# A change to a kernel

A Trainium2 kernel in raw Bass. Each change is traced through the code before it is run; then its result is given, and at the end why.

## The inputs

From the reference program:

~~~python
D_MODEL = 1024
BATCH = 1
SEQ = 512
DEPTH = 1
N_HEADS = 8
HEAD_DIM = 64
ATTN_WIDTH = N_HEADS * HEAD_DIM
MOBA_BLOCK = 256
MOBA_TOPK = 3
Q_CHUNK = 128
POOL_WINDOWS = (2, 4, 8, 16)
N_POOL_GROUPS = len(POOL_WINDOWS)
POOL_WIDTH = D_MODEL // 2
POOL_GROUP_IN = POOL_WIDTH // N_POOL_GROUPS
POOL_GROUP_OUT = D_MODEL // N_POOL_GROUPS
N_BRANCHES = 2
IN_PROJ_WIDTH = 3 * ATTN_WIDTH + POOL_WIDTH + N_BRANCHES * D_MODEL
N_EXPERT_GROUPS = 4
EXPERTS_PER_GROUP = 8
N_EXPERTS = N_EXPERT_GROUPS * EXPERTS_PER_GROUP
TOP_K_INNER = 2
EXPERT_HIDDEN = 256
N_ADA = 6
EPS = 1e-6
kernel_name = "hybrid_moba_pool_hiermoe_adaln"
_drawn_inputs = setup_inputs
def setup_inputs(seed: int = 0) -> dict:
    key = jax.random.key(seed)
    ks = jax.random.split(key, 24)
    f32 = jnp.float32
    L, D = DEPTH, D_MODEL
    def nrm(k, shape, s):
        return jax.random.normal(k, shape, f32) * s
    return {
        "x": nrm(ks[0], (BATCH, SEQ, D), 1.0),
        "c": nrm(ks[1], (BATCH, D), 1.0),
        "w_ada": nrm(ks[2], (L, D, N_ADA * D), 0.5 * D ** -0.5),
        "b_ada": nrm(ks[3], (L, N_ADA * D), 0.01),
        "norm1": 1.0 + nrm(ks[4], (L, D), 0.05),
        "w_in": nrm(ks[5], (L, D, IN_PROJ_WIDTH), D ** -0.5),
        "q_norm": 1.0 + nrm(ks[6], (L, HEAD_DIM), 0.05),
        "k_norm": 1.0 + nrm(ks[7], (L, HEAD_DIM), 0.05),
        "w_attn_up": nrm(ks[8], (L, ATTN_WIDTH, D), ATTN_WIDTH ** -0.5),
        "w_pool": nrm(ks[9], (L, N_POOL_GROUPS, POOL_GROUP_IN, POOL_GROUP_OUT), POOL_GROUP_IN ** -0.5),
        "pool_scale": 1.0 + nrm(ks[10], (L, D), 0.1),
        "w_out": nrm(ks[11], (L, D, D), D ** -0.5),
        "norm2": 1.0 + nrm(ks[12], (L, D), 0.05),
        "w_router_g": nrm(ks[13], (L, D, N_EXPERT_GROUPS), D ** -0.5),
        "b_router_g": nrm(ks[14], (L, N_EXPERT_GROUPS), 0.01),
        "w_router_e": nrm(ks[15], (L, D, N_EXPERTS), D ** -0.5),
        "b_router_e": nrm(ks[16], (L, N_EXPERTS), 0.01),
        "w1": nrm(ks[17], (L, N_EXPERT_GROUPS, EXPERTS_PER_GROUP, D, EXPERT_HIDDEN), D ** -0.5),
        "w3": nrm(ks[18], (L, N_EXPERT_GROUPS, EXPERTS_PER_GROUP, D, EXPERT_HIDDEN), D ** -0.5),
        "w2": nrm(ks[19], (L, N_EXPERT_GROUPS, EXPERTS_PER_GROUP, EXPERT_HIDDEN, D), EXPERT_HIDDEN ** -0.5),
    }
def setup_inputs(seed=0):
    import zlib
    import numpy as np
    out = dict(_drawn_inputs(seed))
    spreads = {}
    factors = {'b_ada': 4.5,
     'norm1': 5.324,
     'q_norm': 8.0,
     'k_norm': 8.0,
     'pool_scale': 3.319,
     'norm2': 3.939,
     'b_router_g': 8.0,
     'b_router_e': 8.0}
    for name, (base, spread) in spreads.items():
        noise = np.random.default_rng([zlib.crc32(name.encode()), seed]).standard_normal(out[name].shape)
        drawn = base * np.exp(spread * noise) if base else spread * noise
        out[name] = __import__('jax').numpy.asarray(drawn.astype(out[name].dtype))
    for name, factor in factors.items():
        out[name] = (out[name] * factor).astype(out[name].dtype)
    return out
~~~

## The kernel

This version passes the check below. Parts that the changes do not touch are left out, as marked.

~~~python
from contextlib import ExitStack
# ... lines 2 to 7 stand in the diff
ACT = mybir.ActivationFunctionType
AX = mybir.AxisListType
P = 128
T, D = 512, 1024
TT, KT = T // P, D // P
HEADS, HD = 8, 64
AW = HEADS * HD
HP = AW // P
PW = D // 2
WINDOWS = (2, 4, 8, 16)
NG, EPG = 4, 8
E = NG * EPG
# ... lines 20 to 23 left out
MAXB = 2 * T // SLOTS
# ... lines 25 to 31 left out
def hybrid_trunk(nc, x, c, w_ada, b_ada, norm1, w_in, q_norm, k_norm, w_attn_up, w_pool, pool_scale, w_out,
# ... lines 33 to 41 left out
    w3_v = w3.rearrange("l g e (p k) f -> (l g e) p (k f)", k=KT)
    w2_v = w2.rearrange("l g e (p k) n -> (l g e) p (k n)", k=FT)
    xn2_d = nc.dram_tensor("xn2_scratch", (T, D), F32).ap()
    y_d = nc.dram_tensor("y_scratch", (2 * T, D), F32).ap()
    ctx = ExitStack()
    with ctx:
        def sb(name, shape, dt=F32):
            return ctx.enter_context(nc.sbuf_tensor(name, shape, dt))
        def sem(name):
# ... lines 51 to 60 stand in the diff
        acc = sb("acc", [P, 2, D])
        probs = sb("probs", [P, 2, 2, CH])
        ident = sb("ident", [P, P])
        ones = sb("ones", [P, P])
        identb = sb("identb", [P, P], BF16)
        maskb = sb("maskb", [P, P], BF16)
        lowb = sb("lowb", [P, P], BF16)
        onesb = sb("onesb", [P, P], BF16)
        fold = sb("fold", [P, SLOTS])
        wr = sb("wr", [P, KT, NG + E])
        br = sb("br", [1, NG + E])
        cols = sb("cols", [P, 12, KT])
# ... lines 73 to 76 left out
        cth = cols[:, 10, :]
# ... lines 78 to 80 left out
        ss = sb("ss", [P, 2, 2, 8])
        nhalf = sb("nhalf", [P, 8])
        tokc = sb("tokc", [P, TT, 2], BF16)
        gidx = sb("gidx", [P, PAIRS], I32)
        sidx = sb("sidx", [P, PAIRS], I32)
        slotv = sb("slotv", [P, PAIRS, 4])
        iotas = sb("iotas", [P, 128])
        xtab = sb("xtab", [P, MAXB + 1], I32)
        cw = sb("cw", [P, 2, TT])
# ... lines 90 to 95 stand in the diff
                n *= s
            v = base[:, start:start + n]
            names = "abcd"[:len(shape)]
            if len(shape) == 1:
                return v
            return v.rearrange(f"p ({' '.join(names)}) -> p {' '.join(names)}", **dict(zip(names[1:], shape[1:])))
        AR = arena[:, :]
        OU = late[:, 0:8192]
        MG = late[:, 8192:12288]
        mergedT = MG.rearrange("p (k t) -> p k t", k=KT)
        slot = [carve(AR, 0, 4096), OU[:, 0:4096], OU[:, 4096:8192], carve(AR, 4096, 4096)]
        qT = carve(AR, 8192, HP, T)
        kT = carve(AR, 10240, HP, T)
        vt = carve(AR, 12288, TT, AW)
        pT = carve(AR, 14336, 4, T)
        attnT = carve(AR, 16384, HP, T)
        sg = carve(AR, 18432, KT, T)
# ... lines 113 to 119 left out
        xn2 = hT[:, :, :].rearrange("p a b -> p (a b)").rearrange("p (t d) -> p t d", t=TT)
# ... lines 121 to 123 left out
        HT = hT[:, :, :].rearrange("p a b -> p (a b)")
# ... lines 125 to 159 left out
        em, eq1, maskf, rm = (work(TT, E) for _ in range(4))
        maskm, oh2b = (work(TT * E // 2).bitcast(BF16).rearrange("p (t e) -> p t e", t=TT) for _ in range(2))
        tok1, tokg = (work(PAIRS) for _ in range(2))
        work = worker(route[:, :], ROUTE)
        oh1, oh2, rk = (work(TT, E) for _ in range(3))
        cnt = work(E)
        nx = [work(E) for _ in range(3)]
        xsum = st[:, 0:2 * MAXB].rearrange("p (h b) -> p h b", h=2)
        posf = work(2, TT)
# ... lines 169 to 184 stand in the diff
        c_loaded = sem("c_loaded")
        c_silu = sem("c_silu")
        small_loaded = sem("small_loaded")
        late_loaded = sem("late_loaded")
        cact_ready = sem("cact_ready")
        silu_ready = sem("silu_ready")
        sidx_ready = sem("sidx_ready")
        g_bias_loaded = sem("g_bias_loaded")
        consts_ready = sem("consts_ready")
        pool_link = sem("pool_link")
        chain = sem("chain")
        x_sq = sem("x_sq")
        x_var = sem("x_var")
        x_rstd = sem("x_rstd")
        xn_ready = sem("xn_ready")
        xT_ready = sem("xT_ready")
        hT_dve = sem("hT_dve")
        hT_act = sem("hT_act")
        ada_used = sem("ada_used")
        ada_rows_done = sem("ada_rows_done")
# ... lines 205 to 210 stand in the diff
        qk_sq = sem("qk_sq")
        qk_var = sem("qk_var")
        qk_rstd = sem("qk_rstd")
        qkT_ready = sem("qkT_ready")
        qkT_drained = sem("qkT_drained")
        pooled = sem("pooled")
        scores_ready = sem("scores_ready")
        negmax_ready = sem("negmax_ready")
        probs_raw = sem("probs_raw")
# ... lines 220 to 295 left out
                step(n, 0)
            with eng.Fori(1, TURNS - 1) as turn:
                for j in range(RING):
                    step(HEAD + j, turn)
            if before_last:
                before_last()
            for n in range(E - RING, E):
                step(n, 0)
        def reached(n, turn, m):
# ... lines 305 to 316 stand in the diff
            else:
                eng.wait_ge(unit_drained_act, u - U_V + 1)
        @block.sync
        def _(sp):
            sp.dma_start(cols[:, C_, :], c.rearrange("b (p k) -> (b p) k", k=KT)).then_inc(c_loaded, 16)
            for n, k in enumerate(CHUNKS):
                if n == 1:
# ... lines 324 to 349 stand in the diff
                sp.dma_start(w13[s][:, 1].rearrange("p k f -> p (k f)"), w3_v[e]).then_inc(w13_loaded[s], 16)
            def load2(e, s):
                sp.dma_start(w2s[s].rearrange("p k n -> p (k n)"), w2_v[e]).then_inc(w2_loaded[s], 16)
            def load_pair(n, turn):
                e = n + turn * RING
                for j in range(2):
                    sp.wait_ge(ab_done, e + (j + 1 - RING))
                    load13(e + j, (n + j) % RING)
                sp.wait_ge(y_done, turn * (RING // 2) + (n // 2 + 1 - RING // 2))
                for j in range(2):
                    load2(e + j, (n + j) % RING)
            for e in range(RING):
                if e == 4:
                    sp.wait_ge(yo_done, 2 * TT)
                load13(e, e)
                if e == 5:
                    sp.wait_ge(idx_psum, 2)
# ... lines 367 to 369 left out
            with sp.Fori(1, TURNS) as turn:
                for j in range(0, RING, 2):
                    load_pair(HEAD + j, turn)
            def overflow(b):
                e = sp.value_load(xtab[0:1, bass.ds(b, 1)], min_val=0, max_val=E - 1)
                for src, dst in ((w1_v, w13[0][:, 0].rearrange("p k f -> p (k f)")),
                                 (w3_v, w13[0][:, 1].rearrange("p k f -> p (k f)")),
                                 (w2_v, w2s[0].rearrange("p k n -> p (k n)"))):
                    sp.dma_start(dst, src[bass.ds(e, 1)].rearrange("o p n -> (o p) n")).then_inc(x_loaded_w, 16)
                sp.wait_ge(x_y, b + 1)
                sp.sem_inc(x_turns, 1)
            sp.wait_ge(y_done, PAIRS)
            overflow_blocks(sp, overflow)
            for i in range(3):
                sp.wait_ge(y_stored[i], 16 * len(range(i, PAIRS, 3)))
            sp.wait_ge(overflow_done, 1)
            for t in range(TT):
                sp.dma_start(yg[:, t].rearrange("p j d -> p (j d)"),
                             y_d[2 * P * t:2 * P * (t + 1), :].rearrange("(p j) d -> p (j d)", j=2)
                             ).then_inc(yg_loaded[t], 16)
            for t in range(TT):
                sp.wait_ge(out_ready, t + 1)
                sp.dma_start(out_v[t], xs[:, t, :]).then_inc(out_stored, 16)
            sp.wait_ge(out_stored, 16 * TT)
        @block.tensor
# ... lines 395 to 401 stand in the diff
                                               xn[:, t, k:D:KT], ident[:, :])
# ... lines 403 to 411 stand in the diff
                m = P * (u % 4)
# ... lines 413 to 422 stand in the diff
                pe.wait_ge(unit_drained_dve, u + 1)
                if u >= 2:
                    pe.wait_ge(qkT_drained, u - 1)
                for j in range(HP):
                    last = nc.tensor.transpose(bank[:, 4 + u % 2, P * j:P * (j + 1)],
                                               qn[:, u % 2, P * j:P * (j + 1)], ident[:, :])
                last.then_inc(qkT_ready, 1)
            def scores(a):
                j, qt = a // TT, a % TT
# ... lines 432 to 436 left out
                for h in range(2):
                    r = slice(HD * h, HD * (h + 1))
                    mm(bank[:, 2 + h, 0:n], qT[r, j, P * qt:P * (qt + 1)], kT[r, j, 0:n], start=True, stop=True)
                for h in range(2):
                    last = mm(bank[:, 2 + h, P * qt:n], identb[:, :], maskb[:, :], start=False, stop=True,
# ... lines 442 to 453 left out
            def pv(a):
# ... lines 455 to 461 left out
                for kt in range(qt + 1):
                    for h in range(2):
                        last = mm(bank[HD * h:HD * (h + 1), 6, q], vt[:, kt, P * j + HD * h:P * j + HD * (h + 1)],
                                  PT[:, a % 2, h, kt, :], start=kt == 0, stop=kt == qt)
                last.then_inc(attn_ready, 1)
            def side(*k):
                n = side_no[k]
                b = side_bank(n)
                if n > FIRST_A + 1:
                    pe.wait_ge(side_drained, n - 1)
                elif n == FIRST_A + 1:
                    pe.wait_ge(attn_drained, STEPS)
                elif n > 0:
                    pe.wait_ge(side_drained, n)
                if k[0] in ("g1", "g2"):
                    pe.wait_ge(ada_used, 2 if k[0] == "g1" else 8)
                    last = mm(bank[:, b, :], ones[:, :], acc[:, k[0] == "g2", CH * k[1]:CH * (k[1] + 1)],
                              start=True, stop=True)
                elif k[0] == "B":
                    m = k[1]
                    pe.wait_ge(pooled, m // 2 + 1)
                    if m == 0:
                        pe.wait_ge(late_loaded, 16 * LATE)
                    last = mm(bank[:, b, :], pw[:, m // 2, P * (m % 2):P * (m % 2) + P], pT[:, m // 2, :],
                              start=True, stop=True)
                elif k[0] == "cols":
                    pe.wait_ge(ada_used, 6)
                    for v in range(2):
                        for kk in range(KT):
                            last = mm(bank[:, b, 8 * v + kk:8 * v + kk + 1], acc[:, v, kk:D:KT], ones[:, 0:1],
                                      start=True, stop=True)
                else:
                    m = k[1]
                    if m == 0:
# ... lines 496 to 502 stand in the diff
                last.then_inc(side_done, 1)
            def ada_rows(v, part_half):
                n = 2 * v + part_half
                pe.wait_ge(slot_loaded[n], 16)
                w = slot[n].rearrange("p (k n) -> p k n", k=4)
                for kk in range(4):
                    k = 4 * part_half + kk
                    for h in range(2):
                        r = 32 * (2 * v + h)
                        last = mm(bank[r:r + 1, 7, :], cols[:, C_, k:k + 1], w[:, kk, CH * h:CH * (h + 1)],
                                  start=k == 0, stop=k == KT - 1, tile_position=(0, r))
                last.then_inc(ada_rows_done, 1)
            def ada_columns(v):
                pe.wait_ge(ada_rows_out, 2 * v + 2)
                for h in range(2):
                    r = 32 * (2 * v + h)
                    for m in range(KT):
                        last = mm(bank[SLOTS * h:SLOTS * (h + 1), 6, 8 * v + m:8 * v + m + 1],
# ... lines 521 to 538 left out
            for u in range(UNITS):
                a = u - U_P
                if 0 <= a < STEPS:
                    scores(a)
                unit_half(u, 0)
                if 1 <= u <= 8:
                    qk_transposes(u - 1)
                if 0 <= a - 1 < STEPS:
                    prob_transposes(a - 1)
# ... lines 548 to 561 stand in the diff
                n = 2 * t + h
                if n >= 2:
# ... lines 564 to 570 stand in the diff
                last.then_inc(yo_done, 1)
            def h2_transposes(t):
                pe.wait_ge(xn2_ready, t + 1)
                if t >= 2:
                    pe.wait_ge(h2T_dve, t - 1)
                    pe.wait_ge(h2T_act, t - 1)
                for k in range(KT):
                    last = nc.tensor.transpose(bank[:, 2 + 2 * (t % 2) + k % 2, P * (k // 2):P * (k // 2 + 1)],
                                               xn2[:, t, k:D:KT], ident[:, :])
                last.then_inc(h2T_psum, 1)
            def router(t):
# ... lines 582 to 584 left out
                for k in range(KT):
                    mm(o, h2T[:, t % 2, k, :], wr[:, k, :], start=k == 0, stop=False)
                mm(o, ones[0:1, :], br[:, :], start=False, stop=True).then_inc(logits_ready, 1)
            pe.wait_ge(side_drained, len(SIDE))
# ... lines 589 to 599 left out
            for t in range(TT):
                for s in range(t):
                    mm(bank[:, 7, 32 * t:32 * (t + 1)], onesb[:, :], maskv[:, s, :], start=s == 0, stop=False)
                mm(bank[:, 7, 32 * t:32 * (t + 1)], lowb[:, :], maskv[:, t, :], start=t == 0, stop=True)
            for s in range(TT):
                last = mm(bank[:, 7, 128:160], onesb[:, :], maskv[:, s, :], start=s == 0, stop=s == TT - 1)
            last.then_inc(rank_ready, 1)
            def slot_sums(g):
                pe.wait_ge(place_ready, g + 1)
                for q in IDX_GROUPS[g]:
                    for c, rhs in ((0, tokc[:, :, :]), (2, oh2b[:, :, 2 * q:2 * q + 2])):
                        for t in range(TT):
                            e = 2 * (q - IDX_GROUPS[g][0])
                            lhs = place[g][t][:, e:e + 2, :].rearrange("p e s -> p (e s)")
                            last = mm(idx_bank(g)[:, 4 * q + c:4 * q + c + 2], lhs, rhs[:, t, :],
# ... lines 615 to 627 left out
            def gate_up(n, turn):
# ... lines 629 to 635 left out
                for k in range(KT):
                    r = slice(SLOTS * (k % 2), SLOTS * (k % 2 + 1))
                    last = mm(bank[r, 2 + n % 2, :].rearrange("p (w f) -> p w f", w=2),
# ... lines 639 to 641 left out
            def fold_halves(n, turn):
# ... lines 643 to 646 left out
                for w in range(2):
                    for ft in range(FT):
                        last = mm(bank[:, 4 + n % 2, SLOTS * (2 * w + ft):SLOTS * (2 * w + ft + 1)],
                                  absb[:, n % 2, F * w + ft:F * (w + 1):FT], fold[:, :], start=True, stop=True)
                last.then_inc(st_done, 1)
            def down(n, turn):
# ... lines 653 to 659 left out
                for ft in range(FT):
                    for h in range(2):
                        for x, s in enumerate(slots):
                            last = mm(bank[SLOTS * x:SLOTS * (x + 1), 6 + h, :], hid[:, x, ft, :],
# ... lines 664 to 680 left out
            def overflow(b):
                pe.wait_ge(x_place, b + 1)
                for n in range(2 * TT):
                    mm(bank[0:SLOTS, 0, 0:2], xplace[:, n, :], tokc[:, n % TT, :],
                       start=n == 0, stop=n == 2 * TT - 1)
                for n in range(TT, 2 * TT):
                    last = mm(bank[0:SLOTS, 0, 2:3], xplace[:, n, :], onesb[:, 0:1],
# ... lines 688 to 696 left out
                for k in range(KT):
                    r = slice(SLOTS * (k % 2), SLOTS * (k % 2 + 1))
                    last = mm(bank[r, 2, :].rearrange("p (w f) -> p w f", w=2), xgT[:, k, 0:SLOTS],
# ... lines 700 to 702 left out
                for w in range(2):
                    for ft in range(FT):
                        last = mm(bank[:, 4, SLOTS * (2 * w + ft):SLOTS * (2 * w + ft + 1)],
# ... lines 706 to 708 left out
                for ft in range(FT):
                    for h in range(2):
                        last = mm(bank[0:SLOTS, 6 + h, :], hid[:, 0, ft, :],
# ... lines 712 to 716 left out
        def _(act):
            sc = nc.scalar
            act.dma_start(cols[:, N1, :], norm1.rearrange("b (p k) -> (b p) k", k=KT)).then_inc(small_loaded, 16)
            act.dma_start(cols[:, N2, :], norm2.rearrange("b (p k) -> (b p) k", k=KT)).then_inc(small_loaded, 16)
            act.dma_start(cols[:, BA:BA + 6, :], bada_v).then_inc(small_loaded, 16)
# ... lines 722 to 726 left out
            sc.activation(cth, cols[:, C_, :], ACT.Tanh, scale=0.5).then_inc(cact_ready, 1)
            for t in range(TT):
                act.wait_ge(x_loaded[t], 16)
                sc.activation(xn[:, t, :], xs[:, t, :], ACT.Square, accum_out=st[:, t:t + 1]).then_inc(x_sq, 1)
            for k in range(1, KT, 2):
                act.wait_ge(ab1_ready, 1)
                act.wait_ge(xT_ready, 4 if k < 6 else 8)
                sc.activation(hT[:, k, :], bank[:, k, :], ACT.Identity, bias=ab1[:, 1, k:k + 1],
                              scale=ab1[:, 0, k:k + 1]).then_inc(hT_act, 1)
            def attend_exp(a):
# ... lines 737 to 740 left out
                for h in range(2):
                    sc.activation(probs[:, a % 2, h, 0:n], bank[:, 2 + h, 0:n], ACT.Exp,
                                  bias=st[:, 18 + h + 4 * (a % 2):19 + h + 4 * (a % 2)],
                                  accum_out=st[:, 28 + h + 4 * (a % 2):29 + h + 4 * (a % 2)]).then_inc(probs_raw, 1)
            def attend_pt(a):
                n = P * (a % TT + 1)
                act.wait_ge(PT_ready, a + 1)
                if a >= 2:
                    act.wait_ge(attn_ready, a - 1)
                sc.copy(PT[:, a % 2].rearrange("p h k q -> p h (k q)")[:, :, 0:n],
                        bank[:, 4:6, 0:n]).then_inc(PT_drained, 1)
            def attend_out(a):
# ... lines 753 to 766 stand in the diff
                    if u >= 1:
                        act.wait_ge(qk_var, u)
                    sc.activation(sqbuf, bank[:, u % 2, :], ACT.Square).then_inc(qk_sq, 1)
                elif u < U_P:
                    sc.copy(vt[:, u - U_V, :], bank[:, u % 2, :]).then_inc(unit_drained_act, 1)
                elif u < U_GP:
                    sc.copy(pT[:, u - U_P, :], bank[:, u % 2, :]).then_inc(unit_drained_act, 1)
                else:
                    m = (u - U_GP) % KT
                    to = m if u >= U_GA else m % 2
                    if U_GP + 2 <= u <= U_GA:
                        act.wait_ge(side_drained, side_no[("B", min(m - 2 if u < U_GA else 7, 7))] + 1)
                    sc.activation(sg[:, to, :], bank[:, u % 2, :], ACT.Tanh, scale=0.5).then_inc(unit_drained_act, 1)
                if 0 <= a - 2 < STEPS:
                    attend_out(a - 2)
            def square(t):
                act.wait_ge(yo_drained, 2 * t + 2)
                if t == 0:
                    act.wait_ge(unit_done, UNITS)
                sc.activation(xn2[:, t, :], xs[:, t, :], ACT.Square,
                              accum_out=st[:, 8 + t:9 + t]).then_inc(x1_sq, 1)
            def modulate(t):
# ... lines 789 to 793 left out
                for k in range(1, KT, 2):
                    last = sc.activation(h2T[:, t % 2, k, :],
# ... lines 796 to 806 left out
            sc.activation(gexp, gdif, ACT.Exp).then_inc(exp_out, 1)
            act.wait_ge(exp_in, 2)
            sc.activation(edif, edif, ACT.Exp).then_inc(exp_out, 1)
            def modulate_gathered(n, turn):
# ... lines 811 to 814 left out
                for k in range(KT // 2, KT):
                    last = sc.activation(xgT[:, k, :], bank[:, 1, P * (k % 4):P * (k % 4 + 1)], ACT.Identity,
                                         bias=ab2[:, 1, k:k + 1], scale=ab2[:, 0, k:k + 1])
                last.then_inc(xgT_act, 1)
            def step(n, turn):
# ... lines 820 to 823 left out
                sc.copy(absb[:, b, :], bank[:, 2 + b, :]).then_inc(ab_drained, 1)
# ... lines 825 to 829 left out
                sc.activation(th[:, b].rearrange("p f s -> p (f s)"), bank[:, 4 + b, 0:FT * SLOTS],
# ... lines 831 to 834 left out
            def overflow(b):
                act.wait_ge(x_ab, b + 1)
                sc.copy(absb[:, 0, :], bank[:, 2, :]).then_inc(x_ab_drained, 1)
                act.wait_ge(x_st, b + 1)
                sc.activation(th[:, 0].rearrange("p f s -> p (f s)"), bank[:, 4, 0:FT * SLOTS],
                              ACT.Tanh, scale=0.5).then_inc(x_th, 1)
            overflow_blocks(act, overflow)
        @block.vector
        def _(dve):
            v = nc.vector
            count = [0]
            def link(ins):
                count[0] += 1
# ... lines 848 to 857 stand in the diff
                    dve.wait_ge(side_done, side_no[("cols",)] + 1)
                for kk in range(4):
                    cc = cols[:, C_, 4 * half + kk:4 * half + kk + 1]
                    if half == 0 and kk == 0:
                        ins = v.tensor_scalar(acc[:, b, :], w[:, kk, :], cc, None, ALU.mult)
                    else:
                        ins = v.scalar_tensor_tensor(out=acc[:, b, :], in0=w[:, kk, :], scalar=cc,
                                                     in1=acc[:, b, :], op0=ALU.mult, op1=ALU.add)
                    if kk < 3:
                        link(ins)
                ins.then_inc(ada_used, 1)
                dve.wait_ge(ada_used, ADA.index(k) + 1)
            dve.wait_ge(cact_ready, 1)
            link(v.scalar_tensor_tensor(out=cols[:, C_, :], in0=cth, scalar=1.0, in1=cols[:, C_, :],
                                        op0=ALU.add, op1=ALU.mult))
            ins = v.tensor_scalar(cols[:, C_, :], cols[:, C_, :], 0.5, None, ALU.mult)
# ... lines 874 to 882 left out
            def norm_cols(src, nrow, dst, jb_scale, jb_shift, done):
                link(v.tensor_tensor(dst[:, 1, :], src[:, 8:16], cols[:, BA + jb_shift, :], ALU.add))
                link(v.tensor_tensor(dst[:, 0, :], src[:, 0:8], cols[:, BA + jb_scale, :], ALU.add))
                v.scalar_tensor_tensor(out=dst[:, 0, :], in0=dst[:, 0, :], scalar=1.0, in1=cols[:, nrow, :],
                                       op0=ALU.add, op1=ALU.mult).then_inc(done, 1)
            for v_ in range(2):
                dve.wait_ge(ada_rows_done, 2 * v_ + 2)
                for r in (64 * v_, 64 * v_ + 32):
                    v.tensor_copy(rows[r:r + 1, :], bank[r:r + 1, 7, :]).then_inc(ada_rows_out, 1)
            dve.wait_ge(ada_cols_done, 1)
            norm_cols(bank[:, 6, :], N1, ab1, 1, 0, ab1_ready)
            dve.wait_ge(ab1_ready, 1)
            for k in range(0, KT, 2):
# ... lines 896 to 901 stand in the diff
                v.tensor_reduce(ss[:, b, 0, :], sqbuf.rearrange("p (h d) -> p h d", h=HEADS), AX.X,
                                ALU.add).then_inc(chain, 1)
                count[0] += 1
                dve.wait_ge(chain, count[0])
                v.tensor_scalar(ss[:, b, 0, :], ss[:, b, 0, :], 1.0 / HD, EPS, ALU.mult, ALU.add).then_inc(qk_var, 1)
            def qk_scale(u):
                b = u % 2
                dve.wait_ge(qk_rstd, u + 1)
                if u >= 2:
# ... lines 911 to 915 left out
            def qk_gain(u):
                dve.wait_ge(qkT_ready, u + 1)
                dst = (qT if u < 4 else kT)[:, :, P * (u % 4):P * (u % 4 + 1)]
                g = qkg[:, 0:1] if u < 4 else qkg[:, 1:2]
                v.tensor_scalar(dst, bank[:, 4 + u % 2, :].rearrange("p (j q) -> p j q", j=HP), g, None,
# ... lines 921 to 937 left out
            def side(*k):
                n = side_no[k]
                b = side_bank(n)
                dve.wait_ge(side_done, n + 1)
                if k[0] in ("g1", "g2"):
                    g = (g1b if k[0] == "g1" else g2b)[:, CH * k[1]:CH * (k[1] + 1)]
                    dve.wait_ge(g_bias_loaded, 32)
                    v.tensor_tensor(g, bank[:, b, :], g, ALU.add).then_inc(side_drained, 1)
                elif k[0] == "cols":
                    norm_cols(bank[:, b, :], N2, ab2, 4, 3, side_drained)
                elif k[0] == "B":
                    m = k[1]
                    if m == 0:
                        dve.wait_ge(xT_ready, 8)
                        dve.wait_ge(late_loaded, 16 * LATE)
                        link(v.tensor_scalar(cols[:, PS, :], cols[:, PS, :], 0.5, None, ALU.mult))
                    dve.wait_ge(unit_drained_act, U_GP - U_V + m + 1)
                    link(v.tensor_scalar(mergedT[:, m, :], bank[:, b, :], cols[:, PS, m:m + 1], None, ALU.mult))
                    v.scalar_tensor_tensor(out=mergedT[:, m, :], in0=sg[:, m % 2, :], scalar=1.0,
                                           in1=mergedT[:, m, :], op0=ALU.add, op1=ALU.mult).then_inc(side_drained, 1)
                else:
                    m = k[1]
                    dve.wait_ge(unit_drained_act, U_GA - U_V + m + 1)
                    link(v.scalar_tensor_tensor(out=sg[:, m, :], in0=sg[:, m, :], scalar=1.0, in1=bank[:, b, :],
# ... lines 962 to 991 stand in the diff
                n = 2 * t + h
                dve.wait_ge(yo_done, n + 1)
                w = slice(CH * h, CH * (h + 1))
                tmp = acc[:, 0, w]
                link(v.tensor_tensor(tmp, bank[:, n % 2, :], g1b[:, w], ALU.mult))
                v.tensor_tensor(xs[:, t, w], tmp, xs[:, t, w], ALU.add).then_inc(yo_drained, 1)
            def modulate(t):
                dve.wait_ge(h2T_psum, t + 1)
                if t >= 2:
# ... lines 1001 to 1031 left out
            v.tensor_tensor(gdif, gl, bc(gbest, S4, 2), ALU.subtract).then_inc(exp_in, 1)
# ... lines 1033 to 1044 left out
            v.tensor_tensor(edif, best2, best1, ALU.subtract).then_inc(exp_in, 1)
# ... lines 1046 to 1063 left out
            def indices(g):
# ... lines 1065 to 1067 left out
                dst, tmp = tokg[:, a:b], tok1[:, a:b]
                link(v.tensor_tensor(tmp, slotv[:, a:b, 0], slotv[:, a:b, 1], ALU.add))
                link(v.tensor_scalar(dst, tmp, 0.0, float(OUT_OF_BOUNDS), ALU.is_equal, ALU.mult))
                link(v.scalar_tensor_tensor(out=dst, in0=dst, scalar=-1.0, in1=tmp, op0=ALU.add, op1=ALU.add))
# ... lines 1072 to 1129 left out
            def overflow_counts():
                link(v.tensor_scalar(nx[0], cnt, float(SLOTS), None, ALU.is_gt))
                for m in range(2, T // SLOTS):
# ... lines 1133 to 1142 left out
                for h in range(2):
                    half = incl[:, E // 2 * h:E // 2 * (h + 1)]
                    S = [P, E // 2, MAXB]
                    link(v.tensor_tensor(xcmp, bc(half, S, 2), iota_b.unsqueeze(1).broadcast_to(S), ALU.is_le))
# ... lines 1147 to 1154 left out
                link(v.tensor_tensor(cnt, incl, nx[0], ALU.subtract))
# ... lines 1156 to 1158 left out
                link(v.tensor_tensor(cnt, cnt, e64, ALU.subtract))
# ... lines 1160 to 1168 left out
            def overflow(b):
                v.tensor_scalar(xrel[:, :], posf.rearrange("p j t -> p (j t)"), xbase[:, :], None,
                                ALU.subtract).then_inc(x_rel, 1)
# ... lines 1172 to 1224 left out
        def _(pool):
            g = nc.gpsimd
            count = [0]
            def link(ins):
                count[0] += 1
                ins.then_inc(pool_link, 1)
                pool.wait_ge(pool_link, count[0])
# ... lines 1232 to 1264 left out
            pool.wait_ge(slot_loaded[0], 32)
            pool.dma_start(cols[:, PS, :], pool_scale.rearrange("b (m p) -> (b p) m", p=P),
# ... lines 1267 to 1277 left out
            for gi, w in enumerate(WINDOWS):
                pool.wait_ge(unit_drained_act, U_P - U_V + gi + 1)
                src, s, b = pT[:, gi, :], 1, 0
                while s < w:
                    dst = ptmp[b]
                    g.tensor_copy(dst[:, 0:s], src[:, 0:s])
                    link(g.tensor_tensor(dst[:, s:T], src[:, s:T], src[:, 0:T - s], ALU.add))
                    src, s, b = dst, 2 * s, 1 - b
                g.tensor_tensor(src[:, 0:w - 1], src[:, 0:w - 1], recip[:, 0:w - 1], ALU.mult)
                link(g.tensor_scalar(src[:, w - 1:T], src[:, w - 1:T], 1.0 / w, None, ALU.mult))
                g.tensor_tensor(pT[:, gi, :], src, pT[:, gi, :], ALU.subtract).then_inc(pooled, 1)
# ... lines 1289 to 1293 left out
            def gather(dst, ix, done):
                pool.indirect_dma_start(out=dst, out_offset=None, in_=xn2_d,
                                        in_offset=bass.IndirectOffsetOnAxis(ap=ix, axis=0),
                                        bounds_check=T - 1, oob_is_err=False).then_inc(done, 16)
            def scatter(src, ix, done):
                pool.indirect_dma_start(out=y_d, out_offset=bass.IndirectOffsetOnAxis(ap=ix, axis=0), in_=src,
                                        in_offset=None, bounds_check=2 * T - 1, oob_is_err=False).then_inc(done, 16)
# ... lines 1301 to 1328 left out
def kernel(**inputs):
# ... lines 1330 to 1339 left out
    args.append(nc.dram_tensor("out_0_dram", (1, T, D), F32, kind="ExternalOutput").ap())
# ... lines 1341 to 1343 left out
~~~

## The check

Each version is built for the chip and then run in the instruction-level simulator with its race detector on. The run must end, and the outputs must be finite and agree with the reference within bounds. A version can fail by a data race, a semaphore race, a deadlock, NaN or inf, wrong values, a read of memory that it has not written, or a refusal by the build. The simulator fills memory that was never written with NaN and refuses most reads of bytes that still belong to an earlier tile.

## Change 1, to the kernel above

~~~diff
--- before.py
+++ after.py
@@ -2,6 +2,7 @@
 import concourse.bass as bass
 from concourse import mybir
 F32 = mybir.dt.float32
+F32R = mybir.dt.float32r
 BF16 = mybir.dt.bfloat16
 I32 = mybir.dt.int32
 ALU = mybir.AluOpType
@@ -51,10 +52,13 @@
             return ctx.enter_context(nc.semaphore(name))
         bank = ctx.enter_context(nc.psum_tensor("bank", [P, 8, CH], F32))
         xs = sb("xs", [P, TT, D])
+        hT_at = nc.sbuf_base
         hT = sb("hT", [P, KT, T])
+        late_at = nc.sbuf_base
         late = sb("late", [P, 2 * 6144])
         g1b = sb("g1b", [P, D])
         g2b = sb("g2b", [P, D])
+        arena_at = nc.sbuf_base
         arena = sb("arena", [P, 4 * 6144])
         ROUTE = 3 * TT * E + 4 * E + 2 * TT
         route = sb("route", [P, ROUTE])
@@ -90,6 +94,10 @@
         xbase = sb("xbase", [P, 1])
         gidxx = sb("gidxx", [P, 1], I32)
         sidxx = sb("sidxx", [P, 1], I32)
+        hL = nc.alloc_sbuf_tensor_at("hT_low", [P, KT, T], F32R, offset=hT_at)
+        hH = nc.alloc_sbuf_tensor_at("hT_high", [P, KT, T], F32R, offset=arena_at + 4 * 4096)
+        wHL = nc.alloc_sbuf_tensor_at("w_in_parts", [P, 2, 2, KT, P], F32R, offset=late_at + 4 * 4096)
+        wH, wL = wHL[:, 0], wHL[:, 1]
         def carve(base, start, *shape):
             n = 1
             for s in shape:
@@ -169,16 +177,21 @@
         xcmp = carve(g1b[:, :], 768, E // 2, MAXB)
         xem = wr[:, :, :].rearrange("p k n -> p (k n)")[:, 0:TT * E].rearrange("p (t e) -> p t e", t=TT)
         ysb = [carve(PR, 1024, D), carve(RT, 0, D), carve(RT, D, D)]
-        CHUNKS = [("ada", 1, 0), ("ada", 1, 1), ("ada", 0, 0), ("ada", 0, 1), ("in", 0), ("in", 1), ("in", 2),
-                  ("ada", 2, 0), ("in", 3), ("ada", 2, 1), ("in", 6), ("ada", 3, 0), ("in", 7), ("ada", 3, 1),
-                  ("in", 4), ("ada", 4, 0), ("ada", 4, 1), ("in", 5), ("ada", 5, 0), ("ada", 5, 1), ("up",),
+        CHUNKS = [("ada", 1, 0), ("ada", 1, 1), ("ada", 0, 0), ("ada", 0, 1), ("in", 0), ("in", 1), ("ada", 2, 0),
+                  ("ada", 2, 1), ("ada", 3, 0), ("ada", 3, 1), ("in", 2), ("ada", 4, 0), ("ada", 4, 1),
+                  ("ada", 5, 0), ("ada", 5, 1), ("in", 3), ("in", 6), ("in", 7), ("in", 4), ("in", 5), ("up",),
                   ("out", 0), ("out", 1)]
+        SLOT = [0, 1, 2, 3, 0, 1, 2, 3, 2, 3, 0, 2, 3, 2, 3, 1, 0, 1, 0, 1, 0, 1, 2]
         at = {k: n for n, k in enumerate(CHUNKS)}
         ADA_NOW = CHUNKS[:4]
         ADA = [k for k in CHUNKS[4:] if k[0] == "ada"]
         IN = [k for k in CHUNKS if k[0] == "in"]
         UNITS = 4 * len(IN)
         U_V, U_P, U_GP, U_GA = 8, 12, 16, 24
+        def slot_of(k):
+            return SLOT[at[k]]
+        def turn_of(k):
+            return SLOT[:at[k] + 1].count(slot_of(k))
         STEPS = HP * TT
         slot_loaded = [sem(f"slot_loaded{i}") for i in range(4)]
         x_loaded = [sem(f"x_loaded{i}") for i in range(TT)]
@@ -205,6 +218,11 @@
         ada_rows_out = sem("ada_rows_out")
         ada_cols_done = sem("ada_cols_done")
         ab1_ready = sem("ab1_ready")
+        hT_used = sem("hT_used")
+        hH_ready = sem("hH_ready")
+        hL_ready = sem("hL_ready")
+        wH_ready = sem("wH_ready")
+        wL_ready = sem("wL_ready")
         unit_done = sem("unit_done")
         unit_drained_dve = sem("unit_drained_dve")
         unit_drained_act = sem("unit_drained_act")
@@ -305,12 +323,15 @@
             return n >= m if isinstance(turn, int) else True
         xplace = MG.bitcast(BF16)[:, 0:2 * TT * SLOTS].rearrange("p (n s) -> p n s", s=SLOTS)
         block = ctx.enter_context(nc.Block())
-        SIDE = ([("g1", 0), ("g1", 1)] + [("B", m) for m in range(KT)] + [("cols",), ("g2", 0), ("g2", 1)]
+        SIDE = ([("g1", 0), ("g1", 1), ("cols",), ("g2", 0), ("g2", 1)] + [("B", m) for m in range(KT)]
                 + [("A", m) for m in range(KT)])
         side_no = {k: n for n, k in enumerate(SIDE)}
         FIRST_A = side_no[("A", 0)]
         def side_bank(n):
             return 7 if n < FIRST_A or (n - FIRST_A) % 2 == 0 else 6
+        def unit_weights(u):
+            w = slot[slot_of(IN[u // 4])].rearrange("p (k n) -> p k n", k=KT)
+            return w[:, :, P * (u % 4):P * (u % 4 + 1)]
         def drained(eng, u):
             if u < U_V:
                 eng.wait_ge(unit_drained_dve, u + 1)
@@ -324,26 +345,32 @@
                     for t in range(TT):
                         sp.dma_start(xs[:, t, :], x_v[t]).then_inc(x_loaded[t], 16)
                 if n >= 4:
-                    old = CHUNKS[n - 4]
+                    old = CHUNKS[max(m for m in range(n) if SLOT[m] == SLOT[n])]
                     if old[0] == "in":
-                        sp.wait_ge(unit_done, 4 * (IN.index(old) + 1))
+                        units = 4 * (IN.index(old) + 1)
+                        if units <= U_P:
+                            sp.wait_ge(unit_done, units)
+                        else:
+                            sp.wait_ge(wL_ready, units - U_P)
                     elif old in ADA_NOW:
                         sp.wait_ge(ada_rows_done, ADA_NOW.index(old) + 1)
                     else:
                         sp.wait_ge(ada_used, ADA.index(old) + 1)
+                if k == ("out", 1):
+                    sp.wait_ge(unit_done, UNITS)
                 if k[0] == "ada":
                     src = ada_v[:, 4 * k[2]:4 * k[2] + 4, D * k[1]:D * (k[1] + 1)]
-                    dst = slot[n % 4].rearrange("p (k n) -> p k n", k=4)
+                    dst = slot[SLOT[n]].rearrange("p (k n) -> p k n", k=4)
                 elif k[0] == "in":
                     src = win_v[:, :, CH * k[1]:CH * (k[1] + 1)]
-                    dst = slot[n % 4].rearrange("p (k n) -> p k n", k=KT)
+                    dst = slot[SLOT[n]].rearrange("p (k n) -> p k n", k=KT)
                 elif k[0] == "up":
                     src = wup_v
-                    dst = slot[n % 4].rearrange("p (k n) -> p k n", k=HP)
+                    dst = slot[SLOT[n]].rearrange("p (k n) -> p k n", k=HP)
                 else:
                     src = wout_v[:, :, CH * k[1]:CH * (k[1] + 1)]
-                    dst = slot[n % 4].rearrange("p (k n) -> p k n", k=KT)
-                sp.dma_start(dst, src).then_inc(slot_loaded[n % 4], 16)
+                    dst = slot[SLOT[n]].rearrange("p (k n) -> p k n", k=KT)
+                sp.dma_start(dst, src).then_inc(slot_loaded[SLOT[n]], 16)
             sp.wait_ge(side_drained, len(SIDE))
             def load13(e, s):
                 sp.dma_start(w13[s][:, 0].rearrange("p k f -> p (k f)"), w1_v[e]).then_inc(w13_loaded[s], 16)
@@ -395,7 +422,7 @@
         def _(pe):
             mm = nc.tensor.matmul
             def chunk_here(k):
-                pe.wait_ge(slot_loaded[at[k] % 4], 16 * (at[k] // 4 + 1))
+                pe.wait_ge(slot_loaded[slot_of(k)], 16 * turn_of(k))
             def x_transposes(ks, t):
                 for k in ks:
                     last = nc.tensor.transpose(bank[:, k, P * t:P * (t + 1)],
@@ -403,9 +430,11 @@
                 last.then_inc(xT_ready, 1)
             def unit_half(u, h):
                 ch = IN[u // 4]
-                w = slot[at[ch] % 4].rearrange("p (k n) -> p k n", k=KT)
+                w = slot[slot_of(ch)].rearrange("p (k n) -> p k n", k=KT)
                 if h == 0:
-                    if u % 4 == 0:
+                    if u >= U_P:
+                        pe.wait_ge(wL_ready, u - U_P + 1)
+                    elif u % 4 == 0:
                         chunk_here(ch)
                     if u >= 2:
                         drained(pe, u - 2)
@@ -413,10 +442,17 @@
                 for k in range(4 * h, 4 * h + 4):
                     if u == 0:
                         pe.wait_ge(hT_act if k % 2 else hT_dve, k // 2 + 1)
+                    if u == U_P:
+                        pe.wait_ge(hL_ready, k + 1)
                     if u < U_P:
                         last = mm(bank[:, u % 2, :], hT[:, k, m:m + P], w[:, k, :], start=k == 0, stop=k == 7)
+                        if u == U_P - 1 and k < KT - 1:
+                            last.then_inc(hT_used, 1)
                     else:
-                        last = mm(bank[:, u % 2, :], w[:, k, m:m + P], hT[:, k, :], start=k == 0, stop=k == 7)
+                        b = u % 2
+                        mm(bank[:, b, :], wH[:, b, k, :], hH[:, k, :], start=k == 0, stop=False)
+                        mm(bank[:, b, :], wH[:, b, k, :], hL[:, k, :], start=False, stop=False)
+                        last = mm(bank[:, b, :], wL[:, b, k, :], hH[:, k, :], start=False, stop=k == 7)
                 if h == 1:
                     last.then_inc(unit_done, 1)
             def qk_transposes(u):
@@ -496,7 +532,7 @@
                         pe.wait_ge(side_drained, n)
                         chunk_here(("up",))
                         pe.wait_ge(attn_drained, STEPS)
-                    wu = slot[at[("up",)] % 4].rearrange("p (k n) -> p k n", k=HP)
+                    wu = slot[slot_of(("up",))].rearrange("p (k n) -> p k n", k=HP)
                     for kk in range(HP):
                         last = mm(bank[:, b, :], wu[:, kk, P * m:P * (m + 1)], attnT[:, kk, :],
                                   start=kk == 0, stop=kk == HP - 1)
@@ -548,14 +584,14 @@
                 unit_half(u, 1)
                 if 0 <= a - 2 < STEPS:
                     pv(a - 2)
-                if u in (U_P, U_P + 1):
-                    side("g1", u - U_P)
+                if u in (3, 4):
+                    side("g1", u - 3)
+                if u == 8:
+                    side("cols")
+                if u in (11, 12):
+                    side("g2", u - 11)
                 if U_GP + 1 <= u <= U_GA:
                     side("B", u - 1 - U_GP)
-                if u == 27:
-                    side("cols")
-            side("g2", 0)
-            side("g2", 1)
             for m in range(KT):
                 side("A", m)
             def project(t, h):
@@ -564,7 +600,7 @@
                     pe.wait_ge(yo_drained, n - 1)
                 if t == 0:
                     chunk_here(("out", h))
-                w = slot[at[("out", h)] % 4].rearrange("p (k n) -> p k n", k=KT)
+                w = slot[slot_of(("out", h))].rearrange("p (k n) -> p k n", k=KT)
                 for k in range(KT):
                     last = mm(bank[:, n % 2, :], mergedT[:, k, P * t:P * (t + 1)], w[:, k, :],
                               start=k == 0, stop=k == KT - 1)
@@ -753,14 +789,27 @@
                 act.wait_ge(attn_ready, a + 1)
                 sc.copy(attnT[:, a // TT, P * (a % TT):P * (a % TT + 1)],
                         bank[:, 6, P * (a % 4):P * (a % 4 + 1)]).then_inc(attn_drained, 1)
+            def weights_high(u):
+                k = IN[u // 4]
+                if u < U_P + 2:
+                    act.wait_ge(ada_used, len(ADA))
+                else:
+                    act.wait_ge(unit_done, u - 1)
+                act.wait_ge(slot_loaded[slot_of(k)], 16 * turn_of(k))
+                sc.copy(wH[:, u % 2], unit_weights(u)).then_inc(wH_ready, 1)
             for u in range(UNITS):
                 a = u - U_P
+                if U_P <= u + 1 < UNITS:
+                    weights_high(u + 1)
+                if u == U_P - 1:
+                    for k in range(KT):
+                        sc.copy(hH[:, k, :], hT[:, k, :]).then_inc(hH_ready, 1)
                 if 0 <= a < STEPS:
                     attend_exp(a)
                 if 0 <= a - 1 < STEPS:
                     attend_pt(a - 1)
                 act.wait_ge(unit_done, u + 1)
-                if u == 3:
+                if u == 0:
                     act.dma_start(g1b[:, :], b_ada[0, 2 * D:3 * D].partition_broadcast(P)).then_inc(g_bias_loaded, 16)
                     act.dma_start(g2b[:, :], b_ada[0, 5 * D:6 * D].partition_broadcast(P)).then_inc(g_bias_loaded, 16)
                 if u < U_V:
@@ -848,10 +897,10 @@
                 ins.then_inc(chain, 1)
                 dve.wait_ge(chain, count[0])
             def ada(k):
-                n, part, half = at[k], k[1], k[2]
+                part, half = k[1], k[2]
                 b = {2: 0, 3: 1, 4: 0, 5: 1}[part]
-                w = slot[n % 4].rearrange("p (k n) -> p k n", k=4)
-                dve.wait_ge(slot_loaded[n % 4], 16 * (n // 4 + 1))
+                w = slot[slot_of(k)].rearrange("p (k n) -> p k n", k=4)
+                dve.wait_ge(slot_loaded[slot_of(k)], 16 * turn_of(k))
                 if half == 0 and part == 4:
                     dve.wait_ge(side_done, 2)
                 if half == 0 and part == 5:
@@ -896,6 +945,10 @@
                 dve.wait_ge(xT_ready, 4 if k < 6 else 8)
                 v.tensor_scalar(hT[:, k, :], bank[:, k, :], ab1[:, 0, k:k + 1], ab1[:, 1, k:k + 1],
                                 ALU.mult, ALU.add).then_inc(hT_dve, 1)
+            def weights_low(u):
+                dve.wait_ge(wH_ready, u - U_P + 1)
+                v.tensor_tensor(wL[:, u % 2], unit_weights(u), wH[:, u % 2].bitcast(F32),
+                                ALU.subtract).then_inc(wL_ready, 1)
             def qk_norm(u):
                 b = u % 2
                 dve.wait_ge(qk_sq, u + 1)
@@ -962,30 +1015,39 @@
                                                 op0=ALU.add, op1=ALU.mult))
                     v.scalar_tensor_tensor(out=mergedT[:, m, :], in0=sg[:, m, :], scalar=0.5, in1=mergedT[:, m, :],
                                            op0=ALU.mult, op1=ALU.add).then_inc(side_drained, 1)
-            ADA_AT = {9: 0, 11: 1, 13: 2, 17: 3, 22: 4, 25: 5}
+            ADA_AT = {1: 0, 2: 1, 3: 2, 4: 3, 6: 4, 7: 5, 9: 6, 10: 7}
             for u in range(UNITS):
                 a = u - U_P
                 if 0 <= a < STEPS:
                     attend_max(a)
+                if U_P <= u + 1 < UNITS:
+                    weights_low(u + 1)
                 if 1 <= u <= 8:
                     qk_gain(u - 1)
                 if u < U_V:
                     qk_norm(u)
                     qk_scale(u)
-                if u in (U_P + 1, U_P + 2):
-                    side("g1", u - U_P - 1)
+                if u in (4, 5):
+                    side("g1", u - 4)
+                if u == 9:
+                    side("cols")
+                if u in (12, 13):
+                    side("g2", u - 12)
                 if U_GP + 2 <= u <= U_GA + 1:
                     side("B", u - 2 - U_GP)
                 if 0 <= a < STEPS:
                     attend_norm(a)
                 if u in ADA_AT:
                     ada(ADA[ADA_AT[u]])
-                if u == 28:
-                    side("cols")
-                    ada(ADA[6])
-            ada(ADA[7])
-            side("g2", 0)
-            side("g2", 1)
+                if u == U_P - 1:
+                    for k in range(KT):
+                        if k < KT - 1:
+                            dve.wait_ge(hT_used, k + 1)
+                        else:
+                            dve.wait_ge(unit_done, U_P)
+                        dve.wait_ge(hH_ready, k + 1)
+                        v.tensor_tensor(hL[:, k, :], hT[:, k, :], hH[:, k, :].bitcast(F32),
+                                        ALU.subtract).then_inc(hL_ready, 1)
             for m in range(KT):
                 side("A", m)
             def residual(t, h):
~~~

### Trace

1. The diff, hunk by hunk.
 - `F32R` is added.
 - `hT_at`, `late_at` and `arena_at` record SBUF bases.
 - `hL`, `hH` and `wHL` are placed by address; `wH, wL` are its halves.
 - `CHUNKS` is reordered, and `SLOT`, `slot_of` and `turn_of` are new.
 - Five semaphores are added: `hT_used`, `hH_ready`, `hL_ready`, `wH_ready`, `wL_ready`.
 - `SIDE` now puts cols and g2 before B; `unit_weights` is new.
 - SP reload waits use `SLOT`, with `wL_ready` for late units and `unit_done` for out 1.
 - On PE, units from 12 on become three F32R matmuls per k. The sides move to u = 3, 4, 8, 11, 12.
 - ACT gains `weights_high` and eight `hH` copies; the bias DMAs move to u = 0.
 - DVE gains `weights_low` and eight `hL` subtractions, with a new `ADA_AT` and new side positions.

2. Placement. `hL` covers `hT`. `hH` starts 4096 floats into `arena`, has 8*512 = 4096 floats, and is exactly slot 3. `wHL` has 2*2*8*128 = 4096 floats at float 4096 of `late`, exactly slot 2. No space is added.

3. Are the slots and turns consistent? Both lists have 23 entries. Slot 0 takes chunks 0, 4, 10, 16, 18, 20; slot 1 takes 1, 5, 15, 17, 19, 21; slot 2 takes 2, 6, 8, 11, 13, 22; slot 3 takes 3, 7, 9, 12, 14. For ("in", 3), n = 15, `turn_of` gives 3 and the wait is 48. Out 1 in slot 2 has turn 6, wait 96. Each reload waits for the previous occupant's reader: n = 10 for `unit_done` 4, n = 15 for 8, n = 16 for 12, n = 17 for `wL_ready` 4, n = 21 for 20. Only one load per slot is in flight, so partial DMA increments cannot stand in for another load.

4. Can the weight parts overwrite live data? First use, u = 12: ACT waits `ada_used` 8, so chunks 13 and 14 are consumed and slots 2 and 3 are free. For u = 14, `wH[:, 0]` waits `unit_done` 13, so unit 12 has been read by PE. PE had itself waited for `wL_ready` 1, so DVE's read of that `wH` is over too. `wL` of unit 14 follows `wH_ready` 3. Out 1 waits `unit_done` 32. The rotation is ordered.

5. Can `hL` destroy `hT` too early? Unit 11 raises `hT_used` for k = 0 to 6, and k = 7 uses `unit_done` 12. The Trainium skill's TensorE page says matmuls complete in program order, so earlier units' reads are over. ACT's read is covered by `hH_ready` k+1. PE waits `hL_ready` k+1 at u = 12, which covers `hH` transitively. Input and output positions coincide, so the in-place subtraction is sound.

6. Moved sides. `SIDE` numbers are g1 0, 1; cols 2; g2 3, 4; B 5 to 12; A 13 to 20. The g1 side at PE u = 3 needs `ada_used` 2, given by DVE at u = 1 and 2. Bank 7 is free by then, because unit 0 waited for all `hT_act` and `hT_dve`. ada part 4 overwrites `acc[:, 0]` after `side_done` 2. Cols at u = 8 needs `ada_used` 6, given at DVE u = 7. Part 5 waits `side_done` 3. g2 at u = 11 needs 8, given at u = 10. Whether scratch buffers of units 0 to 8 share `acc` or `g1b` is in omitted lines.

7. Does the start of the split path make progress? DVE iteration 11 calls `weights_low(12)` and needs `wH_ready` 1. ACT iteration 11 begins with `weights_high(12)`, whose inputs are `ada_used` 8 from DVE iteration 10 and n = 15 after `unit_done` 8. Then ACT's `hH` copies and DVE's `hL` follow. PE unit 11 does not need either. This closes.

8. Middle trip with the new cross-engine link. ACT iteration 18 runs `weights_high(19)`, raising `wH_ready` to 8, then before its gate tanh waits for B 0 drained, `side_drained` 6. DVE iteration 18 runs `weights_low(19)`, needing `wH_ready` 19-12+1 = 8, and afterwards `side("B", 0)`. ACT's copy comes before its own wait, so this trip passes. Iteration 23 waits for B 5, which DVE drains in iteration 23; needed and available `wH_ready` are both 13.

9. Is iteration 24 alike? The ACT line is `side_no[("B", min(m - 2 if u < U_GA else 7, 7))] + 1`. At u = 24 it selects B 7, so ACT waits `side_drained` 13. DVE drains B under `if U_GP + 2 <= u <= U_GA + 1: side("B", u - 2 - U_GP)`; B 7 therefore belongs to DVE iteration 25, one later than ACT's iteration.

10. Follow DVE iteration 25. Before that side comes `if U_P <= u + 1 < UNITS: weights_low(u + 1)`, thus `weights_low(26)`, whose first line waits `wH_ready` for 26-12+1 = 15. The only increment is in `weights_high`, one per unit. ACT iterations 11 to 24 ran it for units 12 to 25, which makes 14. The fifteenth is `weights_high(26)` at the head of ACT iteration 25.

11. Can ACT reach iteration 25? Its wait for `side_drained` 13 precedes the tanh of unit 24 in iteration 24. DVE cannot supply the thirteenth increment before passing `wH_ready` 15. Earlier DVE sides give g1 2, cols 1, g2 2 and B 0 to 6, which is 7, so 12 in all. Each queue stands behind its wait: ACT holds at 12 of 13, DVE at 14 of 15. No other engine raises either semaphore in the printed lines. The old code had no `weights_low` ahead of the side, so ACT's look-ahead to B 7 was harmless then.

12. Remaining checks. Both operands of each new matmul are F32R in SBUF and the output is an FP32 bank of 512 columns. The accumulation flags start once at k = 0 and end at k = 7. The final loads `load13` still follow all sides. How closely the split sum tracks the reference is not reached.

13. Forecast: the circular wait between ACT at unit 24 and DVE at iteration 25 depends on fixed program order, so it is met on every schedule. The unseen aliases of `acc` and `g1b` are only possible faults and rank below it. The run should stop with ACT and DVE waiting on each other, and PE and SP starved behind them.

Verdict before the run: it deadlocks (chance of passing: 3 in 100).

### Result

The version deadlocked.

~~~text
DeadlockException: Deadlock detected!
simulate(): machine quiescent with 47 timeline(s) still parked — deadlock:
  core 0 I-1215: parked on SemWait { wait: SyncWait { sync_type: semaphore, id: 152, ant_name: Some("attn_drained"), wait_mode: sem_ge_imm, wait_value: Some(11), wait_reg: None }, receive_overhead_ns: 29 }
  core 0 I-2718: parked on SemWait { wait: SyncWait { sync_type: semaphore, id: 154, ant_name: Some("side_drained"), wait_mode: sem_ge_imm, wait_value: Some(13), wait_reg: None }, receive_overhead_ns: 8 }
[cut]
~~~

## Trying a fix

Step 11 found it. I-2718, `side_drained` 13, is ACT's wait at unit 24. I-1215, `attn_drained` 11, is likely PE's `pv(11)`, starved of ACT's `attend_out(10)` behind that wait. DVE must drain B 7 before `weights_low(26)`; moving that call below the sides keeps ACT's `sg` guard.

~~~diff
--- before.py
+++ after.py
@@ -1021,6 +1021,4 @@
                 if 0 <= a < STEPS:
                     attend_max(a)
-                if U_P <= u + 1 < UNITS:
-                    weights_low(u + 1)
                 if 1 <= u <= 8:
                     qk_gain(u - 1)
@@ -1036,4 +1034,6 @@
                 if U_GP + 2 <= u <= U_GA + 1:
                     side("B", u - 2 - U_GP)
+                if U_P <= u + 1 < UNITS:
+                    weights_low(u + 1)
                 if 0 <= a < STEPS:
                     attend_norm(a)
~~~

In iteration 25 DVE now needs only `side_done` 13 and `unit_drained_act` 16, both reached, before it raises `side_drained` to 13; ACT then runs `weights_high(26)`. PE's unit u still gets its `wL` from DVE iteration u - 1, before `attend_norm`. Counts and space stay unchanged. Remaining risk: the F32R sum's accuracy, and aliases or waits after unit 25 that the deadlock hid. Chance of passing: 84 in 100.

The patched version passed the check.

The pass confirms that `weights_low(26)` ahead of B 7 on DVE closed the cycle with ACT's wait. The patched version was not run on a chip. The patch cures the cycle and keeps the split; it gives up DVE's earlier `weights_low` ahead of the sides. "needs only" is too narrow: `attend_max(13)` still comes first. Naming `pv(11)` rests on left-out lines. ACT could instead wait for B 6 at unit 24 and B 7 at unit 25, because `sg` alternates by `m % 2`.

## Why change 1 failed

The rule comes from the code: each engine runs its own program in order, and a wait ends only when its increments exist. Before the change, no DVE wait for work of ACT's iteration 25 stood ahead of B 7, so the clamped look-ahead was harmless. A chip would hang too (not run): the Trainium skill's page on hangs lists an unsatisfiable set of semaphore waits as a cause.

The trace in hindsight. The forecast was right, and steps 9 to 11 decided it. The printed part of the message names no engine and does not show DVE's wait. That wait follows from the printed code, and the repair, which moves only that call, bears it out. Step 6 left open whether scratch buffers share `acc` or `g1b`, on left-out lines. Step 12 left the accuracy of the split sum open. The patched version has the same buffers and arithmetic, so its pass settles both for this check.

To carry over. When a per-iteration handshake is added between two in-order engines, compare its place on each engine with every existing wait that ties the two together, directly or through a third engine, above all with those that look one iteration ahead. Test the boundary trip where an index is clamped, not only a middle trip.
